# A change to a kernel

A Trainium2 kernel in Tile. Each change is traced through the code before it is run; then its result is given, and at the end why.

## The inputs

From the reference program:

~~~python
D_MODEL = 1024
BATCH = 1
SEQ = 1024
DEPTH = 1
N_META = 16
BLOCK = 128
LEAD_PAD = BLOCK - N_META
SB_HEAD_DIM = 64
SB_WIDTH = D_MODEL // 2
SB_HEADS = SB_WIDTH // SB_HEAD_DIM
HG_HEAD_DIM = 128
HG_WIDTH = D_MODEL - SB_WIDTH
HG_HEADS = HG_WIDTH // HG_HEAD_DIM
MIX_WIDTH = SB_WIDTH + HG_WIDTH
IN_SPLITS = [SB_WIDTH, SB_WIDTH, SB_WIDTH, HG_WIDTH, HG_WIDTH, HG_WIDTH, HG_WIDTH]
IN_PROJ_WIDTH = sum(IN_SPLITS)
N_GROUPS = 4
EXPERTS_PER_GROUP = 8
N_EXPERTS = N_GROUPS * EXPERTS_PER_GROUP
TOP_K_IN_GROUP = 2
EXPERT_FF = D_MODEL // 2
MOE_BLOCK = 128
EPS = 1e-6
kernel_name = 'hymba_stickbreak_hgrn2_hier_moe'
_drawn_inputs = setup_inputs
def setup_inputs(seed: int = 0) -> dict:
    key = jax.random.key(seed)
    ks = jax.random.split(key, 18)
    f32 = jnp.float32
    def nrm(k, shape, scale):
        return jax.random.normal(k, shape, f32) * scale
    return {
        'x': nrm(ks[0], (BATCH, SEQ, D_MODEL), 1.0),
        'meta_tokens': nrm(ks[1], (N_META, D_MODEL), 1.0),
        'lb_logits': nrm(ks[2], (DEPTH + 1, HG_WIDTH), 0.1).at[-1].add(2.0),
        'g_mix': 1.0 + nrm(ks[3], (DEPTH, D_MODEL), 0.02),
        'w_in': nrm(ks[4], (DEPTH, D_MODEL, IN_PROJ_WIDTH), D_MODEL ** -0.5),
        'sb_gain': 1.0 + nrm(ks[5], (DEPTH, SB_WIDTH), 0.02),
        'hg_gain': 1.0 + nrm(ks[6], (DEPTH, HG_WIDTH), 0.02),
        'w_out': nrm(ks[7], (DEPTH, MIX_WIDTH, D_MODEL), MIX_WIDTH ** -0.5),
        'g_ffn': 1.0 + nrm(ks[8], (DEPTH, D_MODEL), 0.02),
        'w_router_group': nrm(ks[9], (DEPTH, D_MODEL, N_GROUPS), D_MODEL ** -0.5),
        'b_router_group': nrm(ks[10], (DEPTH, N_GROUPS), 0.01),
        'w_router_expert': nrm(ks[11], (DEPTH, D_MODEL, N_EXPERTS), D_MODEL ** -0.5),
        'b_router_expert': nrm(ks[12], (DEPTH, N_EXPERTS), 0.01),
        'w_expert_gate': nrm(ks[13], (DEPTH, N_EXPERTS, D_MODEL, EXPERT_FF), D_MODEL ** -0.5),
        'w_expert_up': nrm(ks[14], (DEPTH, N_EXPERTS, D_MODEL, EXPERT_FF), D_MODEL ** -0.5),
        'w_expert_down': nrm(ks[15], (DEPTH, N_EXPERTS, EXPERT_FF, D_MODEL), EXPERT_FF ** -0.5),
        'g_final': 1.0 + nrm(ks[16], (D_MODEL,), 0.02),
    }
def setup_inputs(seed=0):
    import zlib
    import numpy as np
    out = dict(_drawn_inputs(seed))
    spreads = {}
    factors = {'hg_gain': 2.984,
     'b_router_group': 12.435,
     'b_router_expert': 13.881,
     'g_final': 8.188,
     'sb_gain': 3.586,
     'g_ffn': 2.886}
    for name, (base, spread) in spreads.items():
        noise = np.random.default_rng([zlib.crc32(name.encode()), seed]).standard_normal(out[name].shape)
        drawn = base * np.exp(spread * noise) if base else spread * noise
        out[name] = __import__('jax').numpy.asarray(drawn.astype(out[name].dtype))
    for name, factor in factors.items():
        out[name] = (out[name] * factor).astype(out[name].dtype)
    return out
~~~

## The kernel

This version passes the check below. Parts that the changes do not touch are left out, as marked.

~~~python
from contextlib import ExitStack
import concourse.bass as bass
import concourse.tile as tile
from concourse import mybir
from concourse._compat import with_exitstack
F32 = mybir.dt.float32
F32R = mybir.dt.float32r
BF16 = mybir.dt.bfloat16
I32 = mybir.dt.int32
U32 = mybir.dt.uint32
AF = mybir.ActivationFunctionType
ALU = mybir.AluOpType
AX = mybir.AxisListType
PSUM = bass.MemoryType.PSUM
DRAM = bass.MemoryType.DRAM
P = 128
T = 1024
M = 16
W = M + T
NT = T // P
D = 1024
KD = D // P
EPS = 1e-6
def bcast(ap, n):
    return bass.AP(tensor=ap.tensor, offset=ap.offset, ap=[[0, P], [1, n]])
# ... lines 26 to 47 left out
):
# ... lines 49 to 52 left out
    def pool(name, bufs, side="left", **kw):
        return tc.tile_pool(name=name, bufs=bufs, side=side, reuse_waits="tile", **kw)
    const = ctx.enter_context(pool("const", 1))
    dram = ctx.enter_context(tc.tile_pool(name="dram", bufs=1, space=DRAM))
    psum = ctx.enter_context(tc.tile_pool(name="psum", bufs=2, space=PSUM))
    def after(first, then):
        tc.add_manual_dep(then.ins, first.ins.name, mybir.DependencyInfo(mybir.DependencyClass.Sync, mybir.DependencyReason.DATA), reason="pace")
    def bank(tag):
        return psum.tile([P, 512], F32, name=tag, tag=tag)
    def bank4(tag):
        return bank(tag).rearrange("p (a b) -> p a b", b=P)
    ones = const.tile([P, P], F32, name="ones")
    nc.vector.memset(ones, 1.0)
    ident = const.tile([P, P], F32, name="ident")
    nc.gpsimd.affine_select(ident, ones, pattern=[[1, P]], compare_op=ALU.is_equal, fill=0.0,
                            base=0, channel_multiplier=-1)
    small = const.tile([P, 18], F32, name="small")
# ... lines 70 to 72 left out
    nc.scalar.activation(small[:, 17:18], zero, AF.Sigmoid)
    def mixed_rows(i, n):
        return mixed[i // 4].rearrange("(u p) d -> p u d", p=P)[:, i % 4:i % 4 + n, :]
    def rstd_of(pl, ss, n, count, tag, eng=nc.vector):
        np_ = ss.shape[0]
        v = pl.tile([P, 2, n], F32, name=tag, tag=tag)
        eng.tensor_scalar(v[:np_, 0, :], ss, 1.0 / count, EPS, op0=ALU.mult, op1=ALU.add)
        nc.gpsimd.tensor_tensor(v[:np_, 1, :], v[:np_, 0, :], mhalf[:np_, :n], op=ALU.pow)
        return v[:, 1, :]
    NE, NG, EG, C = 32, 4, 8, 112
    rt = ctx.enter_context(pool("rt", 1))
    iota = rt.tile([P, P], F32, name="iota")
    nc.gpsimd.iota(iota, pattern=[[1, P]], base=0, channel_multiplier=0, allow_small_or_imprecise_dtypes=True)
    tokb = rt.tile([P, NT], F32, name="tokb")
    nc.gpsimd.iota(tokb, pattern=[[P, NT]], base=-T, channel_multiplier=1, allow_small_or_imprecise_dtypes=True)
    eid = rt.tile([P, NT, 2], F32, name="eid")
    rank = rt.tile([P, NT, 2], F32, name="rank")
    gate = rt.tile([P, NT, 2], F32, name="gate")
    tab = rt.tile([P, 2, NE], F32, name="tab")
    idx = rt.tile([P, NE], I32, name="idx")
    cnt = rt.tile([P, NE], F32, name="cnt")
    mixed = [dram.tile([4 * P, D], F32, name=f"mixed{i}") for i in range(2)]
    mrows = dram.tile([T, D], F32, name="mrows")
    a_ctx, m_ctx, h_ctx, w_ctx = ExitStack(), ExitStack(), ExitStack(), ExitStack()
    apool = a_ctx.enter_context(pool("apool", 1, side="right"))
    aH = apool.tile([P, KD, W], F32R, name="aH")
    aL = apool.tile([P, KD, W], F32R, name="aL")
    mc = m_ctx.enter_context(pool("mc", 1))
    FULL = [(0, 346), (346, 348), (694, 346)]
    START = [(0, 272), (272, 384), (656, 384)]
    REAL = [(M, 512), (M + 512, 512)]
# ... lines 104 to 107 left out
    gm = att.tile([P, NT + 1, P], F32, name="gm", tag="av", bufs=1).rearrange("p a b -> p (a b)")[:, :D]
    def load_rows(i):
        n = M if i < 0 else P
        xt = att.tile([P, W], F32, name="xt", tag="beta", bufs=4)[:n, :D]
        nc.sync.dma_start(xt, meta_tokens if i < 0 else x2[P * i:P * i + P])
        return xt
    def norm_rows(i, xt):
        n = M if i < 0 else P
        c0 = 0 if i < 0 else M + P * i
        ss = att.tile([P, 1], F32, name="xss")[:n]
        xn = att.tile([P, W], F32, name="xn", tag=("kh", "kl")[i % 2])[:n, :D]
# ... lines 119 to 121 left out
        for h in range(2):
            pt = bank4("tr")
            for k in range(4):
                nc.tensor.transpose(pt[:, k, :n], xn[:, (4 * h + k) * P:(4 * h + k + 1) * P], ident[:n, :n])
            hi = aH[:, 4 * h:4 * h + 4, c0:c0 + n]
            nc.scalar.activation(hi, pt[:, :, :n], AF.Copy)
            done = nc.vector.tensor_sub(aL[:, 4 * h:4 * h + 4, c0:c0 + n], pt[:, :, :n], hi.bitcast(F32))
        return done
    def merge(*streams, until=None):
        live = list(streams)
        while live:
            st = min(live, key=lambda q: q[0])
            try:
                ns = next(st[1])
                st[0] = max(q[0] for q in live) + 1e-3 if ns is None else st[0] + ns / st[2]
            except StopIteration:
                live.remove(st)
                if st is until:
                    return
# ... lines 141 to 144 left out
    def load_block():
        col = next(blocks, None)
        if col is not None:
            raws.append((col, wp.tile([P, KD, P], F32, name="wraw")))
            nc.sync.dma_start(raws[-1][1], w_in_k[:, :, col:col + P])
    def split_block(eng=nc.vector):
        if raws:
            col, raw = raws.pop(0)
            hi = wp.tile([P, KD, P], F32R, name="whi")
            nc.scalar.activation(hi, raw, AF.Copy)
            lo = wp.tile([P, KD, P], F32R, name="wlo")
            eng.tensor_tensor(lo, raw, hi.bitcast(F32), op=ALU.subtract)
            halves.append((col, hi, lo))
    def project_chunk(hi, lo, c0, n, evac, at=None):
        ps = bank("pj")
        for k in range(KD):
            nc.tensor.matmul(ps[:, :n], lhsT=hi[:, k], rhs=aH[:, k, c0:c0 + n], start=k == 0, stop=False)
            nc.tensor.matmul(ps[:, :n], lhsT=hi[:, k], rhs=aL[:, k, c0:c0 + n], start=False, stop=False)
            nc.tensor.matmul(ps[:, :n], lhsT=lo[:, k], rhs=aH[:, k, c0:c0 + n], start=False, stop=k == KD - 1)
            if k == KD // 2 - 1:
                if at is not None:
                    at()
                yield 12 * 0.42 * n
        evac(c0, n, ps[:, :n])
        yield 12 * 0.42 * n
    def project(col, chunks, evac):
        got, hi, lo = halves.pop(0)
        assert got == col
        load_block()
        for ci, (c0, n) in enumerate(chunks):
            yield from project_chunk(hi, lo, c0, n, evac, split_block if ci == 1 else None)
    def to_tokens(stage_t, dst, first, last):
        slots = list(range(first, last))
        while slots:
            grp, slots = slots[:4], slots[4:]
# ... lines 180 to 185 left out
            if grp[0] == 0:
                nc.scalar.activation(dst[:M, 0, :], pt[:M, 0, :], AF.Copy)
                nc.scalar.activation(dst[:, 1:len(grp), :], pt[:, 1:len(grp), :], AF.Copy)
            else:
                nc.scalar.activation(dst[:, grp[0]:grp[-1] + 1, :], pt[:, :len(grp), :], AF.Copy)
    sbg = mc.tile([P, 512], F32, name="sbg")
    hgg = mc.tile([P, 512], F32, name="hgg")
    def pair_tiles():
        QS = [att.tile([P, T], F32R, name=f"qs{h}", tag="qs") for h in range(2)]
        KH = [att.tile([P, W], F32R, name=f"kh{h}", tag="kh") for h in range(2)]
        KL = [att.tile([P, W], F32R, name=f"kl{h}", tag="kl") for h in range(2)]
        V = att.tile([P, NT + 1, P], F32, name="av", bufs=1)
        return QS, KH, KL, V
    def pair_project(pr, QS, KH, KL, V, between):
        vs = stg.tile([P, NT + 1, P], F32, name="stg").rearrange("p a b -> p (a b)")
        def ev_v(c0, n, ps):
            nc.scalar.activation(vs[:, c0:c0 + n], ps, AF.Copy)
        def ev_k(c0, n, ps):
            for h in range(2):
                a, b = slice(64 * h, 64 * h + 64), slice(64 - 64 * h, 128 - 64 * h)
                c = slice(c0, c0 + n)
                nc.scalar.activation(KH[h][a, c], ps[a], AF.Copy)
                nc.vector.tensor_sub(KL[h][a, c], ps[a], KH[h][a, c].bitcast(F32))
                nc.scalar.activation(KH[h][b, c], ps[a], AF.Copy)
                nc.vector.tensor_copy(KL[h][b, c], KL[h][a, c].bitcast(F32))
        def ev_q(c0, n, ps):
            c = slice(c0 - M, c0 - M + n)
            for h in range(2):
                a, b = slice(64 * h, 64 * h + 64), slice(64 - 64 * h, 128 - 64 * h)
                nc.scalar.activation(QS[h][a, c], ps[a], AF.Copy)
                nc.vector.tensor_sub(QS[h][b, c], ps[a], QS[h][a, c].bitcast(F32))
        yield from project(512 + P * pr, FULL, ev_k)
# ... lines 218 to 224 left out
    def pair_attend(pr, QS, KH, KL, V, groups=(4, 4), stored=None):
        beta = {}
        def weights(i, h):
            S = M + P * (i + 1)
            nch = -(-S // 512)
            cut = [(c * S // nch) // 2 * 2 for c in range(nch)] + [S]
            bt = beta[i, h] = att.tile([P, W], F32, name="beta", bufs=4)
            keep = att.tile([P, W + 1], F32, name="keep", bufs=2)
            q = QS[h][:, P * i:P * i + P]
            for a, b in zip(cut[:-1], cut[1:]):
                z = bank("z")
                n = max(b - a, 256)
                nc.tensor.matmul(z[:, :n], lhsT=q, rhs=KH[h][:, a:a + n], start=True, stop=False)
                nc.tensor.matmul(z[:, :n], lhsT=q, rhs=KL[h][:, a:a + n], start=False, stop=True)
                nc.scalar.activation(bt[:, a:b], z[:, :b - a], AF.Sigmoid, scale=0.125)
                nc.scalar.activation(keep[:, a:b], z[:, :b - a], AF.Sigmoid, scale=-0.125)
            d = slice(S - P, S)
            nc.gpsimd.affine_select(bt[:, d], bt[:, d], pattern=[[-1, P]], compare_op=ALU.is_gt,
                                    fill=0.0, base=0, channel_multiplier=1)
# ... lines 244 to 250 left out
        def turn(i, h):
# ... lines 252 to 254 left out
            while slots:
                g, slots = slots[:4], slots[4:]
                pt = bank4("tr")
                t = att.tile([P, 4, P], F32, name="wT", bufs=5)
# ... lines 259 to 263 left out
                if g[0] == 0:
                    nc.vector.tensor_copy(t[:M, 0, :], pt[:M, 0, :])
                    nc.scalar.activation(t[:, 1:len(g), :], pt[:, 1:len(g), :], AF.Copy)
                elif stored is None:
                    nc.vector.tensor_copy(t[:, :len(g), :], pt[:, :len(g), :])
                else:
                    nc.scalar.activation(t[:, :len(g), :], pt[:, :len(g), :], AF.Copy)
                grp.append(t)
            return grp
        def finish(o4, i0, G):
            o8 = o4[:, :G, :].rearrange("p b (h d) -> p (b h) d", d=64)
            y = att.tile([P, 2 * G, 64], F32, name="oy", bufs=1)
            nc.scalar.activation(y, o8, AF.Square)
            ss = att.tile([P, 8], F32, name="oss")
# ... lines 278 to 289 left out
        for i in range(NT):
            end = next(e for e in ends if e > i)
            G = groups[ends.index(end)]
# ... lines 293 to 297 left out
            for h in range(2):
                wT.append(turn(i, h))
                yield 109 * (i + 2)
            for _ in pending:
                pass
            o = bank("o")
            for s in range(i + 2):
                n = M if s == 0 else P
                for h in range(2):
                    a = slice(64 * h, 64 * h + 64)
                    nc.tensor.matmul(o[a, :P], lhsT=V[:n, s, a], rhs=wT[h][s // 4][:n, s % 4, :],
                                     start=s == 0, stop=s == i + 1)
            oT = att.tile([P, P], F32, name="oT", bufs=3)
            nc.scalar.activation(oT, o[:, :P], AF.Copy)
            yield 270 * (i + 2)
            if u == 0:
# ... lines 314 to 318 left out
        if stored is None:
            tail.append(pending)
        else:
            for _ in pending:
                pass
    lbt = mc.tile([8, P], F32, name="lbt")
# ... lines 325 to 327 left out
    lbs = mc.tile([P, 4, 4], F32, name="lbs")
# ... lines 329 to 334 left out
    scT = hgp.tile([P, NT, P], F32, name="scT")
    def make_masks(last):
        for B in (1, 2, 4, 8, 16):
            n = 64 // B
            m = mc.tile([P, n, B], F32, name=f"mask{B}")
            after(last, nc.gpsimd.affine_select(m, ones[:, :64].rearrange("p (n b) -> p n b", b=B), pattern=[[-2 * B, n], [0, B]],
                                                compare_op=ALU.is_ge, fill=0.0, base=0, channel_multiplier=1))
            nc.gpsimd.affine_select(m, m, pattern=[[2 * B, n], [0, B]], compare_op=ALU.is_ge, fill=0.0,
                                    base=B - 1, channel_multiplier=-1)
            masks[B] = m.rearrange("p n b -> p (n b)").bitcast(U32)
        after(last, nc.gpsimd.memset(scT, 0.0))
    def head_tiles():
        Q2 = hgp.tile([P, NT, 192], F32, name="Q2", tag="Q2")
        F = hgp.tile([P, W], F32, name="F", tag="F")
        kR = hgp.tile([P, W], F32, name="kR")
        V = hgp.tile([P, NT + 1, P], F32, name="hv")
        return Q2, F, kR, V
    def head_project(hd, Q2, F, kR, V):
        st = stg.tile([P, NT + 1, P], F32, name="stg").rearrange("p a b -> p (a b)")
        def ev_f(c0, n, ps):
            c = slice(c0, c0 + n)
            nc.scalar.activation(F[:, c], ps, AF.Sigmoid)
            nc.scalar.activation(kR[:, c], ps, AF.Sigmoid, scale=-1.0)
            nc.gpsimd.tensor_scalar(F[:, c], F[:, c], lbc[:, hd:hd + 1], lb[:, hd:hd + 1], op0=ALU.mult, op1=ALU.add)
            nc.gpsimd.tensor_scalar(kR[:, c], kR[:, c], lbc[:, hd:hd + 1], 1.0, op0=ALU.mult, op1=ALU.mult)
        def ev_i(c0, n, ps):
            nc.scalar.activation(st[:, c0:c0 + n], ps, AF.Copy)
        def ev_q(c0, n, ps):
            s = hgp.tile([P, 520], F32, name="hsg", tag="hsg", bufs=2)[:, :512]
            nc.scalar.activation(s, ps, AF.Sigmoid)
            c = (c0 - M) // P
            nc.vector.tensor_tensor(Q2[:, c:c + 4, 0:P], ps.rearrange("p (c t) -> p c t", t=P),
                                    s.rearrange("p (c t) -> p c t", t=P), op=ALU.mult)
# ... lines 368 to 371 left out
        else:
# ... lines 373 to 395 left out
            yield from project_chunk(ih, il, *START[1], ev_i)
            last = norm_rows(7, xs.pop(7))
            make_masks(last)
            nc.sync.dma_start(sbg, bcast(sb_gain, 512))
            nc.sync.dma_start(hgg, bcast(hg_gain, 512))
# ... lines 401 to 406 left out
    def head_gate(hd, G):
        def ev_g(c0, n, ps):
            s = hgp.tile([P, 520], F32, name="hsg", tag="hsg", bufs=2)[:, :512]
            nc.scalar.activation(s, ps, AF.Sigmoid)
            nc.vector.tensor_tensor(s, ps, s, op=ALU.mult)
            c = (c0 - M) // P
            pt = bank4("tr")
            for u in range(4):
                nc.tensor.transpose(pt[:, u, :], s[:, P * u:P * u + P], ident)
            nc.vector.tensor_tensor(G[:, c:c + 4, :], pt, hgg[:, None, P * hd:P * hd + P].to_broadcast([P, 4, P]), op=ALU.mult)
        yield from project(3072 + P * hd, REAL, ev_g)
    def head_scores(qC, Q2, F, kR):
# ... lines 419 to 421 left out
        for B in (1, 2, 4, 8, 16, 32, 64):
# ... lines 423 to 459 left out
            Tn = hgp.tile([P, na], F32, name=f"T{2 * B}", **(dict(tag="hsg", bufs=2) if B == 1 else {}))
# ... lines 461 to 468 left out
    def head_out(hd, qC, Tb, kR, V, g_tile):
        KT = stg.tile([P, NT + 1, P], F32, name="stg")
# ... lines 471 to 473 left out
        Y = hgp.tile([P, NT, P], F32, name="hY", tag="F")
        for g in range(2):
            U = bank4("tr")
# ... lines 477 to 482 left out
            for u in range(4):
                c = 4 * g + u
                S2 = hgp.tile([P, P], F32, name="S", bufs=3)
# ... lines 486 to 489 left out
                S = S2
                nc.tensor.matmul(o[:, u, :], lhsT=scT[:, c, :], rhs=V[:, c + 1, :], start=True, stop=False)
                nc.tensor.matmul(o[:, u, :], lhsT=qC[:, P * c:P * c + P], rhs=S, start=False, stop=True)
                yield 440
            y = Y[:, 4 * g:4 * g + 4, :]
            nc.scalar.activation(y, o, AF.Square)
            ss = hgp.tile([P, 4], F32, name="hss", bufs=2)
            nc.vector.tensor_reduce(ss, y, axis=AX.X, op=ALU.add)
            r = rstd_of(hgp, ss, 4, P, "rh")
            late.append((g, o, y, r))
            if g == 0:
                continue
# ... lines 502 to 507 left out
    for u in range(4):
# ... lines 509 to 516 left out
        qC = hgp.tile([P, T], F32, name="qC")
        rest, g_tile = [], []
        def gate_block():
            g_tile.append(hgp.tile([P, NT, P], F32, name="hG", tag="Q2"))
            yield from head_gate(u, g_tile[0])
        def head_mix():
            Tb = yield from head_scores(qC, Q2, F, kR)
            rest.append(head_out(u, qC, Tb, kR, V, g_tile))
            if u < 3:
                yield from rest[0]
# ... lines 527 to 531 left out
    stored = [0]
    last = [0, pair_attend(3, *pair, groups=(2, 2, 2, 2), stored=stored), 32000]
    side = [0, gate_block(), 52000]
    merge(last, side, until=side)
    w_ctx.close()
    a_ctx.close()
    NA, NB_ = 10, 8
    ringB = ctx.enter_context(pool("ringB", NB_, side="right"))
    wop = o_ctx.enter_context(pool("wop", 2, side="right"))
    FIRST, THEN = (0, 1, 4, 5), (2, 3, 6, 7)
    wo = {q: [ringB.tile([P, 2, D], F32R, name=f"wo{q}{u}", tag="w") for u in range(2)] for q in (0, 2, 1)}
    def split_out(ks, tag):
        raw = {}
        for n, k in enumerate(ks + (None,)):
            if k is not None:
                raw[k] = wop.tile([P, D], F32, name="wraw", **tag)
# ... lines 548 to 550 left out
            j = ks[n - 1]
            hi, lo = (w[:, j % 2, :] for w in wo[j // 2])
            nc.scalar.activation(hi, raw[j], AF.Copy)
            nc.vector.tensor_sub(lo, raw[j], hi.bitcast(F32))
            yield 300
    def router_weights():
        nc.sync.dma_start(gff, bcast(g_ffn, D))
        nc.gpsimd.memset(wr, 0.0)
        nc.sync.dma_start(wr[:, :, :NG], w_router_group[0].rearrange("(k p) n -> p k n", p=P))
        nc.sync.dma_start(wr[:, :, 8:], w_router_expert[0].rearrange("(k p) n -> p k n", p=P))
        nc.sync.dma_start(rbias[:, :NG], bcast(b_router_group, NG))
        nc.sync.dma_start(rbias[:, 8:], bcast(b_router_expert, NE))
        nc.sync.dma_start(grow, g_ffn.rearrange("o (k p) -> (o k) p", p=P))
        gp = bank("tr")
        nc.tensor.transpose(gp[:, :KD], grow, ident[:KD, :KD])
        nc.scalar.activation(gcol[:, :, 0], gp[:, :KD], AF.Copy)
        nc.gpsimd.tensor_tensor(wr, wr, gcol.to_broadcast([P, KD, 8 + NE]), op=ALU.mult)
    def load_mixed(i, k0):
        mx_t = wop.tile([P, 2, 2 * P], F32, name="mxt")
        nc.sync.dma_start(mx_t, mixed_rows(i, 1)[:, 0].rearrange("p (a c) -> p a c", a=2)[:, :, P * k0:P * k0 + 2 * P])
        return mx_t
    def load_sum(i, src):
        ht = wop.tile([P, D], F32, name="ht")
        nc.sync.dma_start(ht, src[P * i:P * i + P])
        return ht
    def turn_mixed(mx_t):
        mH = wop.tile([P, 4, P], F32R, name="mH")
        mL = wop.tile([P, 4, P], F32R, name="mL")
        pt = bank4("tr")
        for k in range(4):
            nc.tensor.transpose(pt[:, k, :], mx_t[:, k // 2, k % 2 * P:k % 2 * P + P], ident)
        nc.scalar.activation(mH, pt, AF.Copy)
        nc.vector.tensor_sub(mL, pt, mH.bitcast(F32))
        return mH, mL
    def half(h, ks, mH, mL, ht):
        hps = bank("pj")
        c = slice(512 * h, 512 * h + 512)
        for k, j in enumerate(ks):
            hi, lo = (w[:, j % 2, c] for w in wo[j // 2])
            nc.tensor.matmul(hps, lhsT=mH[:, k], rhs=hi, start=k == 0, stop=False)
            nc.tensor.matmul(hps, lhsT=mH[:, k], rhs=lo, start=False, stop=False)
            nc.tensor.matmul(hps, lhsT=mL[:, k], rhs=hi, start=False, stop=k == 3)
        nc.vector.tensor_add(ht[:, c], hps, ht[:, c])
        return 2600
    rings = [None, ringB]
    def piece(shape, n):
        return rings[0 if 2 <= n % (NA + NB_) < 2 + NA else 1].tile(shape, F32, name="w", tag="w")
    FLY = [1]
    flying = []
    def paced(t, src):
        flying.append(nc.sync.dma_start(t, src))
        if len(flying) > FLY[0]:
            after(flying[-1 - FLY[0]], flying[-1])
    def load_piece(sel, part, n):
        if part < 4:
            j, w = part // 2, (w_expert_gate, w_expert_up)[part % 2]
            t = piece([P, 4, 512], n)
            paced(t, w[0, sel].rearrange("o (p k) n -> p (o k) n", p=P)[:, 4 * j:4 * j + 4, :])
        else:
            j = part - 4
            t = piece([P, 2, D], n)
            paced(t, w_expert_down[0, sel].rearrange("o (p k) n -> p (o k) n", p=P)[:, 2 * j:2 * j + 2, :])
        return t
    pieces = []
    def load_until(n):
        while len(pieces) < min(n, 6 * NE):
            e, part = divmod(len(pieces), 6)
            pieces.append(load_piece(slice(e, e + 1), part, len(pieces)))
    def route(i, rp, r):
        V = nc.vector
        lg = wk.tile([P, 8 + NE], F32, name="lg", bufs=1)
        V.scalar_tensor_tensor(lg, rp[:, :8 + NE], r, rbias, op0=ALU.mult, op1=ALU.add)
        gl8, le = lg[:, :8], lg[:, 8:].rearrange("p (g e) -> p g e", g=NG)
        gm8 = wk.tile([P, 8], F32, name="gm8")
        V.max(gm8, gl8)
        gi = wk.tile([P, 8], U32, name="gi")
        V.max_index(gi, gm8, gl8)
        out_of = wk.tile([P, NG], F32, name="outof", bufs=1)
        V.tensor_tensor(out_of, iota[:, :NG], gi[:, 0:1].to_broadcast([P, NG]), op=ALU.not_equal)
        V.scalar_tensor_tensor(le, out_of[:, :, None].to_broadcast([P, NG, EG]), -3.0e38, le, op0=ALU.mult, op1=ALU.add)
        e8 = wk.tile([P, 8], F32, name="e8")
        V.max(e8, lg[:, 8:])
        ei = wk.tile([P, 8], U32, name="ei")
        V.max_index(ei, e8, lg[:, 8:])
        A = wk.tile([P, 2, NE], F32, name="A", bufs=1)
        V.tensor_tensor(A, iota[:, None, :NE].to_broadcast([P, 2, NE]), ei[:, 0:2, None].to_broadcast([P, 2, NE]), op=ALU.is_equal)
        As = wk.tile([P, NE], F32R, name="As", bufs=1)
        V.tensor_add(As, A[:, 0, :], A[:, 1, :])
        return A, As, (gl8, gm8, e8, ei)
    def gates(i, A, gl8, gm8, e8, ei):
        V = nc.vector
        d = wk.tile([P, NG], F32, name="gd", bufs=1)
        V.tensor_scalar(d, gl8[:, :NG], gm8[:, 0:1], None, op0=ALU.subtract)
        dv = wk.tile([P, 2], F32, name="dv")
        V.tensor_sub(dv[:, 0:1], e8[:, 0:1], e8[:, 1:2])
        V.tensor_sub(dv[:, 1:2], e8[:, 1:2], e8[:, 0:1])
        sp = wk.tile([P, NG], F32, name="gsp", bufs=1)
        sn = wk.tile([P, NG], F32, name="gsn", bufs=1)
# ... lines 649 to 653 left out
        pg = wk.tile([P, 2], F32, name="pg")
# ... lines 655 to 658 left out
        gv = wk.tile([P, 2, NE], F32, name="gv", bufs=1)
        V.tensor_tensor(gv, A, gate[:, i, :, None].to_broadcast([P, 2, NE]), op=ALU.mult)
        return gv
    def place(i, A, As, at):
        V = nc.vector
        rp = bank("tr")
        nc.tensor.matmul(rp[:, :NE], lhsT=ones, rhs=asum, start=True, stop=False)
        nc.tensor.matmul(rp[:, :NE], lhsT=tri, rhs=As, start=False, stop=True)
        tv = wk.tile([P, 2, NE], F32R, name="tv", bufs=1)
        V.tensor_scalar(tv, A, tokb[:, i:i + 1], None, op0=ALU.mult)
        jk = wk.tile([P, 2, NE], F32, name="rj", bufs=1)
        V.tensor_tensor(jk, A, rp[:, None, :NE].to_broadcast([P, 2, NE]), op=ALU.mult)
        V.tensor_reduce(rank[:, i, :], jk, axis=AX.X, op=ALU.add)
        ohs = wk.tile([P, 2, C], F32R, name="soh", bufs=1)
# ... lines 673 to 696 left out
    NF = 4
    ready = []
    def out_project():
        units = [(i, 0) for i in range(NF, NT)] + [(i, j) for i in range(NF) for j in range(2)] + [(i, 1) for i in range(NF, NT)]
        def norm(i, ht, mt, ss):
            if i < NT - 1:
                nc.gpsimd.dma_start(out2[P * i:P * i + P], ht)
            v = wk.tile([P, 2], F32, name="rm")
            nc.vector.tensor_scalar(v[:, 0:1], ss[:, 0:1], ss[:, 1:2], EPS, op0=ALU.add, op1=ALU.add)
            nc.gpsimd.tensor_tensor(v[:, 1:2], v[:, 0:1], mhalf[:, 0:1], op=ALU.pow)
            r = v[:, 1:2]
            nc.vector.scalar_tensor_tensor(mt, ht.rearrange("t (p k) -> t k p", k=KD), r, gff.rearrange("t (p k) -> t k p", k=KD),
                                           op0=ALU.mult, op1=ALU.mult)
            nc.gpsimd.dma_start(mrows[P * i:P * i + P, :], mt.rearrange("t k p -> t (k p)"))
            if i == NT - 1:
                nc.gpsimd.dma_start(out2[P * i:P * i + P], ht)
            return r
        def turn_h(ht, hT, h):
            pt = bank4("tr")
            for k in range(4):
                nc.tensor.transpose(pt[:, k, :], ht[:, (4 * h + k) * P:(4 * h + k + 1) * P], ident)
            nc.scalar.activation(hT[:, 4 * h:4 * h + 4, :], pt, AF.Copy)
        def logits(rp, hT, h):
            for k in range(4 * h, 4 * h + 4):
                nc.tensor.matmul(rp[:, :8 + NE], lhsT=hT[:, k, :], rhs=wr[:, k, :], start=k == 0, stop=k == KD - 1)
        def sums_of(u):
            i, j = units[u]
            return load_sum(i, x2 if j == 0 else out2) if j == 0 or i >= NF else ht
# ... lines 725 to 728 left out
        for u, (i, j) in enumerate(units):
# ... lines 730 to 736 left out
            if rings[0]:
                load_until(min(len(pieces) + 2, NA + (2 if (0 in [v[1] for v in units[u:]]) else 6)))
            yield half(0, ks, *mHL, ht)
            if j == 1:
                mt = wk.tile([P, KD, P], F32, name="mt", bufs=1)
                ss = wk.tile([P, 2], F32, name="ss2")
                sq = mt.rearrange("t k p -> t (k p)")
                nc.scalar.activation(sq[:, :512], ht[:, :512], AF.Square, scale=D ** -0.5, accum_out=ss[:, 0:1])
            if was:
                hT = wop.tile([P, KD, P], F32, name="mT", bufs=1)
                rp = bank("tr")
                for h in range(2):
                    turn_h(was[1], hT, h)
                    yield 440
                for h in range(2):
                    logits(rp, hT, h)
                    yield 850
                placing = place(was[0], *route(was[0], rp, was[2]))
# ... lines 755 to 759 left out
            else:
                hT = wop.tile([P, KD, P], F32, name="mT", bufs=1)
                turn_h(ht, hT, 0)
            for ns in placing:
                yield ns
                break
            if not more:
                rp = bank("z")
                logits(rp, hT, 0)
            yield half(1, ks, *mHL, ht)
            if j == 1:
                nc.scalar.activation(sq[:, 512:], ht[:, 512:], AF.Square, scale=D ** -0.5, accum_out=ss[:, 1:2])
            yield from placing
            if not more:
                turn_h(ht, hT, 1)
                logits(rp, hT, 1)
            if j == 1:
                was = i, ht, norm(i, ht, mt, ss)
# ... lines 778 to 785 left out
    def all_sums():
        yield from split_out(FIRST, dict(tag="ht", bufs=2))
        load_until(2)
        sums = out_project()
        while len(wo) < 4:
            yield next(sums)
        for _ in split_out(THEN, dict(tag="mT", bufs=1)):
            for _ in range(2):
                yield next(sums)
        router_weights()
        ready.append(True)
        yield from sums
    side = [last[0], all_sums(), 45000]
    hout = [last[0], rest[0], 50000]
    merge(last, side, hout, until=hout)
    h_ctx.close()
    wk = o_ctx.enter_context(pool("wk", 2, side="right"))
    wo[3] = [wk.tile([P, 2, D], F32R, name=f"wo3{u}", bufs=1) for u in range(2)]
    gff = wk.tile([P, D], F32, name="gff", bufs=1)
    wr = wk.tile([P, KD, 8 + NE], F32, name="wr", bufs=1)
    rbias = wk.tile([P, 8 + NE], F32, name="rbias", bufs=1)
    nc.vector.memset(rbias, -3.0e38)
    gcol = wk.tile([P, KD, 1], F32, name="gcol", bufs=1)
    grow = wk.tile([KD, P], F32, name="grow", bufs=1)
    tri = wk.tile([P, P], F32R, name="tri", bufs=1)
    nc.gpsimd.affine_select(tri, ones, pattern=[[1, P]], compare_op=ALU.is_gt, fill=0.0, base=0, channel_multiplier=-1)
    asum = wk.tile([P, NE], F32, name="asum", bufs=1)
    nc.vector.memset(asum, 0.0)
    merge(last, side, until=last)
    m_ctx.close()
    rings[0] = ctx.enter_context(pool("ringA", NA))
    merge(side)
    load_until(NA + NB_)
    FLY[0] = 3
    o_ctx.close()
    ex = ctx.enter_context(pool("ex", 1))
    NX = 2
    xgs = [ex.tile([P, D], F32, name=f"xg{u}") for u in range(NX)]
    for t in xgs:
        nc.gpsimd.memset(t, 0.0)
    spl = ctx.enter_context(pool("spl", 3))
    def gather(dst, src, ix):
        nc.gpsimd.indirect_dma_start(out=dst, out_offset=None, in_=src,
                                     in_offset=bass.IndirectOffsetOnAxis(ap=ix, axis=0),
                                     bounds_check=T - 1, oob_is_err=False)
    def expert_tokens(xg):
        for h in range(2):
            pt = bank4("tr")
            for k in range(4):
                nc.tensor.transpose(pt[:, k, :C], xg[:C, (4 * h + k) * P:(4 * h + k + 1) * P], ident[:C, :C])
            yield slice(4 * h, 4 * h + 4), pt[:, :, :C]
    def gather_in(e):
        gather(xgs[e % NX][:C], mrows[:, :], idx[:C, e:e + 1])
    def expert_in(e):
        mH = ex.tile([P, KD, C], F32R, name="emH", bufs=2)
        mL = ex.tile([P, KD, C], F32R, name="emL", bufs=2)
        for s4, pt in expert_tokens(xgs[e % NX]):
            nc.scalar.activation(mH[:, s4, :], pt, AF.Copy)
            nc.vector.tensor_sub(mL[:, s4, :], pt, mH[:, s4, :].bitcast(F32))
        if e + NX < NE:
            gather_in(e + NX)
        return mH, mL
    def split(w):
        wh = spl.tile([P, 2, 512], F32R, name="wh")
        wl = spl.tile([P, 2, 512], F32R, name="wl")
        nc.scalar.activation(wh, w, AF.Copy)
        nc.vector.tensor_sub(wl, w, wh.bitcast(F32))
        return wh, wl
    def hidden(gps, ups):
        hb = ex.tile([P, 4, P], F32, name="hb", bufs=2)[:C]
        nc.scalar.activation(hb, gps.rearrange("t (p k) -> t k p", k=4), AF.Silu)
        nc.vector.tensor_tensor(hb, ups.rearrange("t (p k) -> t k p", k=4), hb, op=ALU.mult)
        return hb
    def turn_hidden(hb):
        pt = bank4("tr")
        for k in range(4):
            nc.tensor.transpose(pt[:, k, :C], hb[:, k, :], ident[:C, :C])
        return pt[:, :, :C]
    def add_rows(y, ix):
        nc.gpsimd.indirect_dma_start(out=out2, out_offset=bass.IndirectOffsetOnAxis(ap=ix, axis=0), in_=y, in_offset=None,
                                     bounds_check=T - 1, oob_is_err=False, compute_op=ALU.add)
    def three(ps, aH, aL, wh, wl, k, last):
        for u in range(2):
            nc.tensor.matmul(ps, lhsT=aH[:, k + u], rhs=wh[:, u], start=k + u == 0, stop=False)
            nc.tensor.matmul(ps, lhsT=aH[:, k + u], rhs=wl[:, u], start=False, stop=False)
            nc.tensor.matmul(ps, lhsT=aL[:, k + u], rhs=wh[:, u], start=False, stop=k + u == last)
    steps = []
    for e in range(NE + 1):
        at = (2, 3, 4, 5) if e < NE - 1 else (1, 1, 2, 2)
        for c in range(8):
            if e < NE:
                steps.append((True, e, c))
            if e > 0:
                steps += [(False, e - 1, d) for d in range(4) if at[d] == c]
    AHEAD = 2
    halves = []
    for e in range(NX):
        gather_in(e)
    mHL = [expert_in(0)]
    live = {}
    def run_steps(upto):
        for n in range(live.get("n", 0), min(upto + AHEAD, len(steps) + AHEAD)):
            live["n"] = n + 1
            if n < len(steps):
                first, e, c = steps[n]
                if first:
                    w = pieces[6 * e + 2 * (c // 4) + c % 2][:, 2 * (c // 2 % 2):2 * (c // 2 % 2) + 2, :]
                else:
                    w = pieces[6 * e + 4 + c % 2][:, :, 512 * (c // 2):512 * (c // 2) + 512]
                halves.append(split(w))
            if n >= AHEAD:
                step(*steps[n - AHEAD], *halves.pop(0))
    def step(first, e, c, wh, wl):
        if first:
            if c == 0:
                live["g"], live["u"] = bank("pj")[:C], bank("z")[:C]
                load_until(6 * e + 18)
            if c == 4 and e + 1 < NE:
                mHL.append(expert_in(e + 1))
            three(live["gu"[c % 2]], *mHL[e], wh, wl, 2 * (c // 2), KD - 1)
            if c == 7:
                live["hb"] = hidden(live["g"], live["u"])
            if (c == 1 - (e == NE - 1) and 0 < e) or (c == 7 and e == NE - 1):
                pt = turn_hidden(live["hb"])
                hH = live["hH"] = ex.tile([P, 4, C], F32R, name="hH")
                hL = live["hL"] = ex.tile([P, 4, C], F32R, name="hL")
                nc.scalar.activation(hH, pt, AF.Copy)
                nc.vector.tensor_sub(hL, pt, hH.bitcast(F32))
        else:
            if c == 0:
                live["y"] = ex.tile([P, D], F32, name="y")[:C]
            if c % 2 == 0:
                live["yps"] = bank("o")[:C]
            three(live["yps"], live["hH"], live["hL"], wh, wl, 2 * (c % 2), 3)
            if c % 2 == 1:
                h = slice(256 * (c - 1), 256 * (c - 1) + 512)
                nc.scalar.activation(live["y"][:, h], live["yps"], AF.Copy, scale=tab[:C, 1, e:e + 1])
            if c == 3 and e < NE - 1:
                add_rows(live["y"], idx[:C, e:e + 1])
    run_steps(12)
    most = rt.tile([P, 1], F32, name="most")
    nc.vector.tensor_reduce(most, cnt, axis=AX.X, op=ALU.max)
    mosti = rt.tile([P, 1], I32, name="mosti")
    nc.vector.tensor_copy(mosti, most)
    biggest = nc.values_load(mosti[0:1, 0:1], min_val=0, max_val=T)
    run_steps(steps.index((True, NE - 1, 0)))
    NR = -(-T // C) - 1
    NB = NR * NE
    with tc.If(biggest > C):
        bb = ex.tile([P, 2, NR, NE], F32, name="bb", tag="emL", bufs=2)
        nc.gpsimd.iota(bb[:, 0], pattern=[[C, NR], [0, NE]], base=C, channel_multiplier=0, allow_small_or_imprecise_dtypes=True)
        nc.gpsimd.iota(bb[:, 1], pattern=[[0, NR], [1, NE]], base=0, channel_multiplier=0, allow_small_or_imprecise_dtypes=True)
        flags = xgs[(NE - 1) % NX].bitcast(I32)[:, :2 * NR * NE].rearrange("p (a r e) -> p a r e", a=2, r=NR)
        nc.vector.tensor_tensor(flags[:, 0], cnt[:, None, :].to_broadcast([P, NR, NE]), bb[:, 0], op=ALU.is_gt)
        nc.vector.tensor_copy(flags[:, 1], bb[:, 1])
        bf = bb.rearrange("p a r e -> p a (r e)")
        fl = flags.rearrange("p a r e -> p a (r e)")
        flying.clear()
        with tc.For_i(0, NB, 1) as b:
            wanted = nc.values_load(fl[0:1, 0, bass.ds(b, 1)], min_val=0, max_val=1)
            with tc.If(wanted > 0):
                ev = nc.values_load(fl[0:1, 1, bass.ds(b, 1)], min_val=0, max_val=NE - 1,
                                    engines=[mybir.EngineType.SP])
                cur = ex.tile([P, 2], F32, name="cur")
                nc.vector.tensor_copy(cur, bf[:, :, bass.ds(b, 1)].rearrange("p a b -> p (a b)"))
                mine = ex.tile([P, 2, NT * 2], F32, name="mine")
# ... lines 952 to 954 left out
                for q in range(2 * NT):
                    i, j = divmod(q, 2)
                    oh = ex.tile([P, C], F32, name="boh", bufs=2)
                    nc.vector.tensor_scalar(oh, iota[:, :C], mine[:, 1, q:q + 1], mine[:, 0, q:q + 1], op0=ALU.is_equal, op1=ALU.mult)
                    mv = ex.tile([P, 2], F32, name="bmv", bufs=2)
                    nc.vector.tensor_copy(mv[:, 0:1], tokb[:, i:i + 1])
                    nc.vector.tensor_copy(mv[:, 1:2], gate[:, i, j:j + 1])
                    nc.tensor.matmul(tp[:C, 0:2], lhsT=oh, rhs=mv, start=q == 0, stop=q == 2 * NT - 1)
                bt = ex.tile([P, 2], F32, name="bt")
                nc.vector.tensor_copy(bt[:C], tp[:C, :2])
                bi = ex.tile([P, 1], I32, name="bi")
                nc.vector.tensor_scalar(bi[:C], bt[:C, 0:1], float(T), None, op0=ALU.add)
                ws = [load_piece(bass.ds(ev, 1), part, 6 * NE + part) for part in range(6)]
                mT = ex.tile([P, KD, C], F32, name="emT", tag="emH", bufs=2)
                gather(xgs[NE % NX][:C], mrows[:, :], bi[:C, 0:1])
                for s4, pt in expert_tokens(xgs[NE % NX]):
                    nc.scalar.activation(mT[:, s4, :], pt, AF.Copy)
                gps, ups = bank("pj")[:C], bank("z")[:C]
                for k in range(KD):
                    for q, ps in ((0, gps), (1, ups)):
                        nc.tensor.matmul(ps, lhsT=mT[:, k], rhs=ws[2 * (k // 4) + q][:, k % 4, :], start=k == 0, stop=k == KD - 1)
                hT = ex.tile([P, 4, C], F32, name="hT", tag="hH")
                nc.scalar.activation(hT, turn_hidden(hidden(gps, ups)), AF.Copy)
                y = ex.tile([P, D], F32, name="y")[:C]
                for h in range(2):
                    c = slice(512 * h, 512 * h + 512)
                    yps = bank("o")[:C]
                    for k in range(4):
                        nc.tensor.matmul(yps, lhsT=hT[:, k, :], rhs=ws[4 + k // 2][:, k % 2, c], start=k == 0, stop=k == 3)
                    nc.scalar.activation(y[:, c], yps, AF.Copy, scale=bt[:C, 1:2])
                add_rows(y, bi[:C, 0:1])
    run_steps(len(steps))
# ... lines 987 to 992 left out
    def last_norm(z, n):
        ss = ex.tile([P, 1], F32, name="fss", bufs=2)[:n]
        nc.scalar.activation(z[:n, 1], z[:n, 0], AF.Square, accum_out=ss)
        r = rstd_of(ex, ss, 1, D, "rf", nc.gpsimd)
        nc.vector.scalar_tensor_tensor(z[:n, 0], z[:n, 0], r[:n], gfi[:n], op0=ALU.mult, op1=ALU.mult)
    zs = []
    for i in range(NT):
        zs.append(piece([P, 2, D], 6 * NE + 8 + i))
        nc.sync.dma_start(zs[i][:, 0], out2[P * i:P * i + P])
    for i in range(NT):
        last_norm(zs[i], P)
        nc.sync.dma_start(out2[P * i:P * i + P], zs[i][:, 0])
    nc.vector.tensor_add(z[:C, 0], z[:C, 0], live["y"])
    last_norm(z, C)
    nc.gpsimd.indirect_dma_start(out=out2, out_offset=bass.IndirectOffsetOnAxis(ap=own, axis=0), in_=z[:C, 0], in_offset=None,
                                 bounds_check=T - 1, oob_is_err=False)
_INS = ['x', 'meta_tokens', 'lb_logits', 'g_mix', 'w_in', 'sb_gain', 'hg_gain', 'w_out', 'g_ffn',
        'w_router_group', 'b_router_group', 'w_router_expert', 'b_router_expert',
        'w_expert_gate', 'w_expert_up', 'w_expert_down', 'g_final']
_OUTS = [((1, 1024, 1024), 'float32')]
def kernel(**inputs):
# ... lines 1014 to 1017 left out
    from concourse.bass_utils import run_bass_kernel_spmd as _run
    nc = _bacc.Bacc("TRN2", target_bir_lowering=False, num_devices=1)
    arrays, args = {}, []
    for name in _INS:
        a = _np.ascontiguousarray(inputs[name])
        arrays[f"in_{name}_dram"] = a
        args.append(nc.dram_tensor(f"in_{name}_dram", a.shape, _mybir.dt.from_np(a.dtype), kind="ExternalInput").ap())
    for i, (shape, dtype) in enumerate(_OUTS):
        dt = _mybir.dt.from_np(_np.dtype(dtype))
        args.append(nc.dram_tensor(f"out_{i}_dram", shape, dt, kind="ExternalOutput").ap())
# ... lines 1028 to 1033 left out
~~~

## The check

Each version is built for the chip and then run in the instruction-level simulator with its race detector on. The run must end, and the outputs must be finite and agree with the reference within bounds. A version can fail by a data race, a semaphore race, a deadlock, NaN or inf, wrong values, a read of memory that it has not written, or a refusal by the build. The simulator fills memory that was never written with NaN and refuses most reads of bytes that still belong to an earlier tile. Tile gives a tile its slot at its first write; tiles of one tag take their slots in the order in which the code first writes them, while other ready work may be reordered; a deadlock over slots is found when the kernel is built.

## Change 1, to the kernel above

~~~diff
--- before.py
+++ after.py
@@ -79,7 +79,7 @@
         eng.tensor_scalar(v[:np_, 0, :], ss, 1.0 / count, EPS, op0=ALU.mult, op1=ALU.add)
         nc.gpsimd.tensor_tensor(v[:np_, 1, :], v[:np_, 0, :], mhalf[:np_, :n], op=ALU.pow)
         return v[:, 1, :]
-    NE, NG, EG, C = 32, 4, 8, 112
+    NE, NG, EG, C = 32, 4, 8, 104
     rt = ctx.enter_context(pool("rt", 1))
     iota = rt.tile([P, P], F32, name="iota")
     nc.gpsimd.iota(iota, pattern=[[1, P]], base=0, channel_multiplier=0, allow_small_or_imprecise_dtypes=True)
@@ -852,7 +852,7 @@
         nc.vector.tensor_sub(wl, w, wh.bitcast(F32))
         return wh, wl
     def hidden(gps, ups):
-        hb = ex.tile([P, 4, P], F32, name="hb", bufs=2)[:C]
+        hb = ex.tile([P, 4, P], F32, name="hb")[:C]
         nc.scalar.activation(hb, gps.rearrange("t (p k) -> t k p", k=4), AF.Silu)
         nc.vector.tensor_tensor(hb, ups.rearrange("t (p k) -> t k p", k=4), hb, op=ALU.mult)
         return hb
~~~

### Trace

1. Hunk one sets `C` from 112 to 104. aside, it touches every `[:C]` slice and, among others, `ohs`, `emH`/`emL`, `hH`/`hL`, `idx[:C]`, PSUM `[:C]` outputs, `If(biggest > C)`, and `NR`. Hunk two removes `bufs=2` from `hb` in `hidden`; pool `ex` was opened with 1, so tag `hb` drops from two slots to one.

2. Is 104 a legal shape? `mH` becomes [128, 8, 104], 3328 bytes per partition where 3584 stood. `lhsT=aH[:, k + u]` then has 104 columns, and the output `bank("pj")[:C]` is 104 partitions × 512 fp32, exactly one 2 KiB bank. In `expert_tokens`, `pt[:, k, :C]` uses columns 128k..128k+103, 512 in the whole bank. All of these shrink, so none leaves its tile.

3. Does the overflow count still cover all tokens? `NR = -(-T // C) - 1`: 1024/112 rounds up to 10, and 1024/104 = 9.85 also rounds up to 10, so NR = 9 and NB = 288 as before. `bb` is 2·9·32 = 576 words against `emL` with 8·104 = 832 words. `flags` takes 576 of the 1024 words of `xgs[1]`. Base and step of the first iota are both `C`, so they follow the change. Capacity 9·104 + 104 = 1040 covers 1024. A count between 105 and 112 would now take the branch, which is built for it. The slot construction in `place` is partly left out and is not guessed at.

4. Is one `hb` slot enough in the steady run? For e = 5: `hidden` is called at (True, 5, 7) and writes `hb`. `turn_hidden(live["hb"])` runs at (True, 6, 1), since `c == 1 - (e == NE - 1)` gives c = 1. The next `hidden` is at (True, 6, 7). The last read precedes the next write, so one slot works there. For e = 0, `0 < e` keeps the turn off, and nothing is read early.

5. What about the last expert? At (True, 31, 0) the condition gives c == 0, so hb(30) is turned there. At (True, 31, 7) hb(31) is written and then turned in the same step. In isolation that also works with one slot.

6. What lies between hb(30)'s write and its read? `run_steps(steps.index((True, NE - 1, 0)))` processes n up to index + 1 and executes `step` only for n − 2 < index. So (True, 30, 7) has executed and written hb(30), while (True, 31, 0) has not. The `tc.If(biggest > C)` block comes next in the code, and `run_steps(len(steps))` follows it.

7. Does that block take an `hb`? It does: `nc.scalar.activation(hT, turn_hidden(hidden(gps, ups)), AF.Copy)`. Its `hidden` makes a tile of the same tag `hb`, first written by the Silu activation inside the `If`. With two slots it took the other one, as hb(29) had been turned at (True, 30, 1). With one slot it must wait for the release of hb(30), which depends on the transposes in `turn_hidden` at (True, 31, 0), traced after the block.

8. Could those transposes be scheduled before the block? They write a `bank4("tr")` tile. The block itself first writes `tr` tiles in `expert_tokens(xgs[NE % NX])` and in its own `turn_hidden`, earlier in the code. Tiles of one tag are first written in code order, so the `tr` tile of hb(30)'s turn cannot precede the block's. The block is a discrete unit that outside work cannot enter. The block waits on the later turn, and the later turn waits on the block: a cycle.

9. Does the runtime value of `biggest` matter? No: the branch is emitted and its slots allocated whatever the counts are, so the cycle is met at build.

10. Do other `ex` tags straddle the block? `hT` has tag `hH`; hH(29) was last read at (False, 29, 3), placed at c = 5 of e = 30, and hH(30) is written after the block, so it is free. `y` is the same. `emH`/`emL` keep `bufs=2`, with expert 31 in one slot and the block in the other. Only `hb` lost its spare.

11. The capacity change closes on the printed lines. The single `hb` slot is held by expert 30 across the overflow block, which needs it before the read that frees it. The forecast is a slot deadlock found at build, certain on every schedule and ahead of any numeric question.

Verdict before the run: it deadlocks (chance of passing: 4 in 100).

### Result

The version deadlocked.

~~~text
DeadlockException: Deadlock detected!
Tile hb_13030 (needed by I-12834, BassTileConditionalBlock from kernel.py::934) is waiting for a slot of tag 'hb' (without tag= or offset=, a tile's tag is its name) of pool 'ex' (bufs=1); all of that tag's slots are held by hb_12831.
Tile wh_13076 (needed by I-13078, InstActivation from kernel.py::851) is waiting for a slot of tag 'wh' (without tag= or offset=, a tile's tag is its name) of pool 'spl' (bufs=3); all of that tag's slots are held by wh_12811, wh_12821, wh_13055.
If the tiles on a line above must be live at the same time, raise bufs= for their tag or give some of them another tag.
  line 1028, in kernel: with _tile.TileContext(nc) as tc:
~~~

## Trying a fix

Steps 6 to 8 found this fault: hb_12831 is expert 30's tile, and hb_13030 is the one that the conditional block wants. The second line follows: wh_12811 and wh_12821 await expert 31's steps. The block needs an `hb` from a slot that it can free itself.

~~~diff
--- before.py
+++ after.py
@@ -852,6 +852,6 @@
         nc.vector.tensor_sub(wl, w, wh.bitcast(F32))
         return wh, wl
-    def hidden(gps, ups):
-        hb = ex.tile([P, 4, P], F32, name="hb")[:C]
+    def hidden(gps, ups, **slot):
+        hb = ex.tile([P, 4, P], F32, name="hb", **slot)[:C]
         nc.scalar.activation(hb, gps.rearrange("t (p k) -> t k p", k=4), AF.Silu)
         nc.vector.tensor_tensor(hb, ups.rearrange("t (p k) -> t k p", k=4), hb, op=ALU.mult)
@@ -975,5 +975,5 @@
                         nc.tensor.matmul(ps, lhsT=mT[:, k], rhs=ws[2 * (k // 4) + q][:, k % 4, :], start=k == 0, stop=k == KD - 1)
                 hT = ex.tile([P, 4, C], F32, name="hT", tag="hH")
-                nc.scalar.activation(hT, turn_hidden(hidden(gps, ups)), AF.Copy)
+                nc.scalar.activation(hT, turn_hidden(hidden(gps, ups, tag="emH", bufs=2)), AF.Copy)
                 y = ex.tile([P, D], F32, name="y")[:C]
                 for h in range(2):
~~~

Expert 31 keeps one `emH` slot; `mT` takes the other, and its last readers are gate and up matmuls inside the block, before the Silu. The block's `hb` needs 512 words of a slot of 832, so nothing grows and `hb` stays single elsewhere. The remaining risks are an unseen second deadlock and the overflow branch running for counts above 104; its printed indices follow `C`. Chance of passing: 88 in 100.

The patched version deadlocked.

~~~text
DeadlockException: Deadlock detected!
Tile emT_12995 (needed by I-12834, BassTileConditionalBlock from kernel.py::934) is waiting for a slot of tag 'emH' of pool 'ex' (bufs=2); only 1 of that tag's slots is held (by emH_12754), but this control-flow block can't start until as many are free as its body uses.
Tile wh_13076 (needed by I-13078, InstActivation from kernel.py::851) is waiting for a slot of tag 'wh' (without tag= or offset=, a tile's tag is its name) of pool 'spl' (bufs=3); all of that tag's slots are held by wh_12811, wh_12821, wh_13055.
If the tiles on a line above must be live at the same time, raise bufs= for their tag or give some of them another tag.
  line 1028, in kernel: with _tile.TileContext(nc) as tc:
~~~

### A second try, on top of the first

The run shows that the patch fell short: `hb` is gone from the message, but its new home was wrong. `emH` has two slots. Expert 31's `mH`, emH_12754, is written at step (True, 30, 4) and read only after the block. The block now makes two `emH` tiles, emT_12995 and its `hb`. The message demands as many free slots as the body uses before the block starts, so an `mT` slot freed halfway does not count: two are wanted and one is free. The `wh` line again follows. One repair is a tag with no slot held across the block. Tag `y` qualifies: its one slot is left after `add_rows` at (False, 29, 3), before the block, and y of expert 30 is written after it. In the body, `hb` is last read before `y` is written.

~~~diff
--- before.py
+++ after.py
@@ -975,5 +975,5 @@
                         nc.tensor.matmul(ps, lhsT=mT[:, k], rhs=ws[2 * (k // 4) + q][:, k % 4, :], start=k == 0, stop=k == KD - 1)
                 hT = ex.tile([P, 4, C], F32, name="hT", tag="hH")
-                nc.scalar.activation(hT, turn_hidden(hidden(gps, ups, tag="emH", bufs=2)), AF.Copy)
+                nc.scalar.activation(hT, turn_hidden(hidden(gps, ups, tag="y")), AF.Copy)
                 y = ex.tile([P, D], F32, name="y")[:C]
                 for h in range(2):
~~~

The body already took `y`'s only slot, so one free slot should still let the block start, just as the many `boh` tiles pass through two slots. `hb` fills 512 of 1024 words, so no slot grows. Inside, `y` waits only for the transposes of `hb`. The risk is that the count of body tiles is not capped at the tag's slots, or that a value goes wrong in the overflow branch. Chance of passing: 88 in 100.

The patched version passed the check.

The run confirms that the slot of `y` satisfies the block: two `y` tiles in one body do not demand two slots of a tag that has only one; they use that slot in turn. It does not show that the overflow branch ran, nor was the patched version run on a chip. The patch cures the fault and keeps both 104 and the single `hb` slot. The first try's "a slot that it can free itself" is not enough: there `emH` had one free at entry where two were wanted. The printed code shows no other caller to mend.

## Why change 1 failed

Two rules decide the case. By the rule given with the check, tiles of one tag are first written in code order, so the later turn's `tr` tile cannot pass those of the block. By the second message, a control-flow block starts only when as many slots of a tag are free as its body uses for the tiles that it makes; a slot that the body frees part-way does not make up for one that is missing at entry. Before the change, `bufs=2` kept one `hb` slot free at entry.

On a chip. The build stops while the instructions are being ordered, so no program exists and nothing reaches a chip.

The trace in hindsight. The forecast was right. Steps 6 to 8 decided it and hold. The trace did not foresee the message's `wh` line, which fits the same cycle: the split weights held wait for steps behind the block. The result bears out step 9, since the build rejected the kernel without any runtime count. Step 3 left the hidden lines of `place` unjudged. The patched version keeps `C` at 104 and passes, so the capacity change was not what stopped the build, and the check's inputs give no wrong values with it. The first try shows what step 10 leaves open: one free `emH` slot is enough for the block's `mT`, but not for an `hb` beside it.

To carry over. When a tag's `bufs` is cut, list every caller of the allocating helper, including those inside a `tc.If` block, and check whether a tile written before the block is still read after it. If so, the block can be given another slot, or a tag with enough slots free before the block starts. Count the tiles that the body makes in a tag, but no more than the tag has slots: two tiles shared the one slot of `y` in turn, while with the two slots of `emH` both had to be free at entry, although `mT` is read out before `hb` is written.
